# A change to a kernel

A Trainium2 kernel in raw Bass. Each change is traced through the code before it is run; then its result is given, and at the end why.

## The inputs

From the reference program:

~~~python
D_MODEL = 1024
BATCH = 1
SEQ = 1024
DEPTH = 2
DEC_BATCH = 8
DEC_SEQ = 8
PAST_LEN = 8192
PAGE_SIZE = 128
N_EVEN = (DEPTH + 1) // 2
N_ODD = DEPTH // 2
HEAD_DIM = 64
SB_HEADS = 8
SB_WIDTH = SB_HEADS * HEAD_DIM
SB_BLOCK = 128
SSM_WIDTH = D_MODEL // 2
SSM_GROUP = 16
SSM_GROUPS = SSM_WIDTH // SSM_GROUP
SSM_STATE = 64
DIL_PATTERNS = ((128, 1), (512, 4), (2048, 16))
DIL_HEADS = 4
DIL_WIDTH = DIL_HEADS * HEAD_DIM
DIL_BLOCK = 128
ML_HEADS = 4
ML_HEAD_DIM = 128
ML_WIDTH = ML_HEADS * ML_HEAD_DIM
ML_CHUNK = 64
D_FF = 4 * D_MODEL
ROPE_THETA = 10000.0
LN_EPS = 1e-5
DN_ALPHA = (2 * DEPTH) ** 0.25
DN_BETA = (8 * DEPTH) ** -0.25
EVEN_IN = 3 * SB_WIDTH + SSM_WIDTH
EVEN_OUT = SB_WIDTH + SSM_WIDTH
ODD_IN = 3 * len(DIL_PATTERNS) * DIL_WIDTH + 4 * ML_WIDTH + 2 * ML_HEADS
ODD_OUT = DIL_WIDTH + ML_WIDTH
kernel_name = "hybrid_sb_s5_dilated_mlstm_step"
~~~

The reference program's inputs, by name, type and shape:

~~~text
x_prompt: float32 [1, 1024, 1024]
x_sample: float32 [8, 8, 1024]
cache_sb_kv: float32 [1, 640, 128, 2, 8, 64]
state_ssm: float32 [1, 8, 2, 32, 64]
cache_dil0_kv: float32 [1, 8, 128, 2, 4, 64]
cache_dil1_kv: float32 [1, 8, 512, 2, 4, 64]
cache_dil2_kv: float32 [1, 8, 2048, 2, 4, 64]
state_mlstm_c: float32 [1, 8, 4, 128, 128]
state_mlstm_n: float32 [1, 8, 4, 128]
state_mlstm_m: float32 [1, 8, 4]
page_table: int32 [8, 64]
w_in_even: float32 [1, 1024, 2048]
w_out_even: float32 [1, 1024, 1024]
sb_bias: float32 [1, 8]
ssm_lambda_re: float32 [1, 32, 64]
ssm_lambda_im: float32 [1, 32, 64]
ssm_log_dt: float32 [1, 32]
ssm_b_re: float32 [1, 32, 64, 16]
ssm_b_im: float32 [1, 32, 64, 16]
ssm_c_re: float32 [1, 32, 16, 64]
ssm_c_im: float32 [1, 32, 16, 64]
ssm_d: float32 [1, 32, 16]
ssm_w_glu: float32 [1, 512, 512]
w_in_odd: float32 [1, 1024, 4360]
w_out_odd: float32 [1, 768, 1024]
mlstm_b_if: float32 [1, 2, 4]
ln_mix_g: float32 [2, 1024]
ln_mix_b: float32 [2, 1024]
ln_ffn_g: float32 [2, 1024]
ln_ffn_b: float32 [2, 1024]
ffn_w1: float32 [2, 1024, 4096]
ffn_w2: float32 [2, 4096, 1024]
~~~

## The kernel

This version passes the check below. Parts that the changes do not touch are left out, as marked.

~~~python
from contextlib import ExitStack
import numpy as np
import concourse.bass as bass
import concourse.mybir as mybir
F32 = mybir.dt.float32
I32 = mybir.dt.int32
F32R = mybir.dt.float32r
ALU = mybir.AluOpType
ACT = mybir.ActivationFunctionType
AX = mybir.AxisListType
P = 128
SEQ = 1024
# ... lines 13 to 31 left out
class Kernel:
    def __init__(self, nc, io, ctx):
        self.nc, self.io, self.ctx = nc, io, ctx
        self.ident = ctx.enter_context(nc.sbuf_tensor("ident", [P, P], F32))
        self.eps = ctx.enter_context(nc.sbuf_tensor("eps", [P, 1], F32))
        self.sems, self.late = [], []
        self.x = self.xT = None
        self.x_given = [io["x_prompt"][0, t * P:(t + 1) * P, :] for t in range(TT - 1)] + [io["x_sample"].rearrange("b s d -> (b s) d")]
    def new_x(self, name, ctx):
        self.x_at = next_left(self.nc)
        self.x = ctx.enter_context(self.nc.sbuf_tensor(name, [P, TT, D], F32))
    def new_xT(self, name, ctx):
        self.xT_at = next_left(self.nc)
        self.xT = ctx.enter_context(self.nc.sbuf_tensor(name, [P, KD, NT], F32))
    def high_xT(self, name):
        return self.nc.alloc_sbuf_tensor_at(name, [P, KD, NT], F32R, offset=self.xT_at)
    def sem(self, name):
        self.sems.append(self.nc.alloc_semaphore(name))
        return self.sems[-1]
    def late_sem(self, name, value):
        sem = self.nc.alloc_semaphore(name)
        self.late.append((sem, value))
        return sem
# ... lines 55 to 61 stand in the diff
    def part(self, k):
        half = self.pieces[0].shape[1]
        return self.pieces[k // half][:, k % half, :]
class Ahead:
    def __init__(self, K, name, shape, source, side="right", at=None):
        self.K, self.source, self.ctx = K, source, ExitStack()
        if at is None:
            self.w = self.ctx.enter_context(K.nc.sbuf_tensor(name, shape, F32, side=side))
        else:
            self.w = K.nc.alloc_sbuf_tensor_at(name, shape, F32, offset=at)
        self.ready = K.nc.alloc_semaphore(name + "_ld")
    def start(self, sp):
        w = self.w[:, :, :] if len(self.w.shape) == 3 else self.w[:, :].rearrange("p (k n) -> p k n", n=self.source.shape[-1])
        sp.dma_start(w, self.source).then_inc(self.ready, 16)
    def close(self):
        self.ctx.close()
        self.K.sems.append(self.ready)
EXP_AND_LN = 6
def load_exp_and_ln(nc):
    nc.scalar.add_instruction(mybir.InstLoadActFuncSet(name=nc.get_next_instruction_name(), act_func_set_id=EXP_AND_LN,
                                                       engine=mybir.EngineType.Activation, ins=[], outs=[]))
class Chain:
    def __init__(self, eng, sem, base=0):
# ... lines 85 to 93 left out
def turn_and_project(K, T, xH, xL, qT_at, uT_at, I, space):
# ... lines 95 to 98 left out
    with ExitStack() as ctx:
# ... lines 100 to 154 left out
        def copy(eng, which, run, split_tile, split_weights):
            split_tile(eng, 0)
            split_weights(eng, 0)
            split_tile(eng, 1)
            split_weights(eng, 1)
            for i, u in enumerate(units):
                s, kind, f, n0, nn = u
                if kind == "v" and s == 0 and 2 <= f + 1 < TT:
                    split_tile(eng, f + 1)
                if i in split_at:
                    split_weights(eng, split_at[i])
                if i % 2 != which:
                    continue
                eng.wait_ge(done, i + 1)
                if kind == "T" and SLABS[s][1] is T["uT"]:
                    run(by_chunk(T["uT"], 2 * SLABS[s][2] + f)[:, :, n0 // DS:(n0 + nn) // DS],
                        banks[i % NB][:, 0:nn].rearrange("p (k t) -> p t k", t=DS))
                elif kind == "T":
                    run(SLABS[s][1][:, 2 * SLABS[s][2] + f, n0:n0 + nn], banks[i % NB][:, 0:nn])
                elif kind == "v":
                    col = HALF * SLABS[s][2]
                    run(T["v"][0:rows_of(f), f, col:col + HALF], banks[i % NB][0:rows_of(f), 0:HALF])
                else:
# ... lines 178 to 184 stand in the diff
                    if t >= RING:
                        sp.wait_ge(turned, 2 * (t - RING + 1))
                    sp.dma_start(ring[0:rows_of(t), t % RING, :], K.x_given[t]).then_inc(x_loaded[t % RING], 16)
                def load_w(s):
                    if OWNER[s] is not None:
                        sp.wait_ge(done, last[OWNER[s]])
                    sp.dma_start(raw[HOME[s]][:, :, :], w_in[:, :, SLABS[s][0]:SLABS[s][0] + HALF]).then_inc(w_loaded[HOME[s]], 16)
                def store(t, kind):
                    r = rows_of(t)
                    rows = (io["sb_kv_prompt"][0, 0, t * P:(t + 1) * P] if t < TT - 1
                            else io["sb_kv_sample"][0].rearrange("b s c h d -> (b s) c h d")).rearrange("t c h d -> t c (h d)")
                    if kind == "v":
                        for s in range(2):
                            which, n = nth[(s, "v", t, 0, HALF)]
                            sp.wait_ge(copied[which], n)
                        sp.dma_start(rows[:, 1, :], T["v"][0:r, t, :]).then_inc(v_stored, 16)
                    else:
                        which, n = nth[(3, "kn", t, 0, 512)]
                        sp.wait_ge(copied[which], n)
                        sp.dma_start(rows[:, 0, :], kn[0:r, t % 2, :]).then_inc(kn_stored[t % 2], 16)
                load_x(0)
                sp.dma_start(K.ident[:, :], io["c_ident"]).then_inc(ident_loaded, 16)
# ... lines 207 to 351 left out
def stick_both(K, T, I, factors):
# ... lines 353 to 355 left out
    with ExitStack() as ctx:
# ... lines 357 to 379 left out
        wnT = pwT[0:NSMP, 2:4, :].rearrange("p a b -> p (a b)")[:, 0:4 * P].rearrange("p (a b) -> p a b", a=4)
        turn_b = [ctx.enter_context(nc.psum_tensor(f"ss_tk{i}", [P, 4, P], F32)) for i in range(3)]
        zw = ctx.enter_context(nc.psum_tensor("ss_zw", [P, 512], F32))
        zb, wb = zw[:, 0:2 * PAGE], zw[:, 2 * PAGE:4 * PAGE]
        ob = ctx.enter_context(nc.psum_tensor("ss_ob", [P, 512], F32))
        zp = [ctx.enter_context(nc.psum_tensor(f"ss_zp{hh}", [P, 512], F32)) for hh in range(2)]
        to = ctx.enter_context(nc.psum_tensor("ss_to", [P, 512], F32))
        op = to[:, CH:CH + P]
        S = {n: K.sem("ss_" + n) for n in (
            "set", "qbd", "zn", "dve", "wn", "wnt", "wntc", "pvn", "newacc", "k_turned", "logits",
            "share", "kept", "summed", "weights", "w_turned", "wT_ready", "pv_done", "om", "sel", "out", "znc", "nkept", "nsh")}
        k_copied = [K.sem("ss_kca"), K.sem("ss_kcv")]
        p_loaded, p_logits, p_left, p_read, p_summed, p_carried, p_weights, p_turned, p_out, p_kept, p_set, p_seen, p_masks = (
            K.sem("sp_" + n) for n in ("ld", "lg", "left", "read", "sum", "car", "w", "trn", "out", "kept", "set", "seen", "masks"))
        p_copied = [K.sem("sp_tca"), K.sem("sp_tcv")]
        moved = [K.sem("sp_mva"), K.sem("sp_mvv")]
        QBD = 1 + 4
        END = STEPS - 1
        factors.rows_at(pwT_at)
        PAD_BLOCKS = 3 * NB // 4
        width = lambda u: P * (blocks[u // 2][3] - blocks[u // 2][2])
        first = lambda k: blocks[k][3] == blocks[k][1] + 1
# ... lines 402 to 408 stand in the diff
                sp.dma_start(hidden[:, CH - P:CH], io["c_strict"]).then_inc(p_loaded, 16)
                for g in range(2, NSTEP):
                    if g >= SLOTS:
                        sp.wait_ge(S["pv_done"], g - SLOTS + 1)
                    I.pages(sp, g)
                sp.wait_ge(p_out, NB)
                factors.load(sp)
            @block.tensor
            def _(pe):
                def turn_keys(g, j):
                    m = 4 * g + j
                    if m >= 3:
                        pe.wait_ge(k_copied[(m - 3) % 2], (m - 3) // 2 + 1)
                    if j % 2 == 0:
                        pe.wait_ge(kv_loaded[g % SLOTS][j // 2], 32 * (g // SLOTS + 1))
                    for c in range(4):
                        mm = pe.transpose(turn_b[m % 3][:, c, :], kv[g % SLOTS][j // 2][:, j % 2, c * P:(c + 1) * P], K.ident[:, :])
                    mm.then_inc(S["k_turned"], 1)
                def scores(g):
                    for which in range(2):
                        pe.wait_ge(k_copied[which], 2 * g + 2)
                    if g == 0:
# ... lines 431 to 513 left out
                pe.wait_ge(moved[1], 1)
# ... lines 515 to 525 left out
                pe.wait_ge(moved[0], 2)
                pe.wait_ge(moved[1], 2)
# ... lines 528 to 555 left out
            def _(v):
# ... lines 557 to 610 left out
                v.tensor_copy(K.xT[:, 0, :], T["qT"][:, 0, :]).then_inc(moved[1], 1)
# ... lines 612 to 624 left out
                v.tensor_copy(K.xT[:, 2, :], T["qT"][:, 2, :]).then_inc(moved[1], 1)
                v.memset(hidden[:, 0:CH - P], 0.0).then_inc(p_set, 1)
                v.memset(seen[:, 0:CH - P], 1.0).then_inc(p_set, 1)
                v.wait_ge(moved[0], 2)
                v.wait_ge(moved[1], 2)
# ... lines 630 to 721 left out
            def _(a):
# ... lines 723 to 759 left out
                a.activation(K.xT[:, 1, :], T["qT"][:, 1, :], ACT.Copy).then_inc(moved[0], 1)
                a.activation(K.xT[:, 3, :], T["qT"][:, 3, :], ACT.Copy).then_inc(moved[0], 1)
                a.wait_ge(moved[1], 2)
# ... lines 763 to 831 left out
        self.K, self.I = K, I
# ... lines 833 to 990 left out
def state_space(K, T, I, F):
# ... lines 992 to 994 left out
    with ExitStack() as ctx:
# ... lines 996 to 1002 left out
        wg = T["wg"] = nc.alloc_sbuf_tensor_at("gp_wg", [P, 4, 512], F32, offset=wg_at)
        wg_loaded = T["wg_loaded"] = K.sem("gp_ld")
        work = sb("work", [P, 2, LC * SJ * SC])
        h0, last, finals = sb("h0", [P, 2, SJ, DB]), sb("last", [P, 2, SJ]), sb("finals", [P, SJ, DB, 2])
        outp = KT[0:SJ, LC // 2, 0:2, :]
        tiny = F.tmpb[:, :, :].rearrange("p j c -> p (j c)").rearrange("p (r j b) -> p r j b", r=2, j=SJ)
        CA = x_flat[:, 0:2 * LC * SJ * 2 * SC].rearrange("p (r t j c) -> p r t j c", r=2, t=LC, j=SJ)
        ring = K.x[:, TT - 1, :].rearrange("p (a n) -> p a n", a=2)
        h0n, cn = F.h0n, F.cn
        outs = work[0:2 * DB, 0, 0:SJ * P].rearrange("p (j s) -> p j s", j=SJ)
        X = flat2(T["kT"][:, :, :]).rearrange("p (r j k) -> p r j k", r=2, j=SJ)
        H = flat2(T["v"][:, :, :])[:, 0:2 * SJ * NC].rearrange("p (r j k) -> p r j k", r=2, j=SJ)
        W = LC * SJ * SC
        wide = lambda a: a.rearrange("p (t j c) -> p t j c", t=LC, j=SJ)
        wa, wb_ = work[:, 0, :], work[:, 1, :]
        ca, cb = wa, wb_
        G = [g.rearrange("p (r n) -> p r n", r=2) for g in (work[:, 0, 0:2 * QUARTER * NCH],
                                                            cpad[:, :, :, :].rearrange("p r j c -> p (r j c)"))]
        banks = [ctx.enter_context(nc.psum_tensor(f"s5_b{i}", [P, 512], F32)) for i in range(8)]
        xb, kb, tb = banks[0:4], banks[4:6], banks[6:8]
        y_set = [banks[4:7], banks[0:3]]
        S = {n: K.sem("s5_" + n) for n in ("padz", "kz", "caz", "own",
                                           "cturn", "cS", "hturn", "h0", "wturn", "bT", "kd", "KT", "xd", "xc", "cat", "ca",
# ... lines 1026 to 1032 stand in the diff
                sp.dma_start(wg[:, :, :], io["ssm_w_glu"][0].rearrange("(k p) n -> p k n", p=P)).then_inc(wg_loaded, 16)
                sp.wait_ge(S["osem"], 5)
                for r in range(2):
                    sp.dma_start(io["ssm_prompt"][0, 0, r].rearrange("g p -> (g p)").rearrange("(j p) -> j p", p=P), outp[:, r, :]).then_inc(S["sto"], 16)
                sp.dma_start(io["ssm_sample"][0].rearrange("b r g p -> (b r) (g p)").rearrange("q (j s) -> q j s", j=SJ), outs).then_inc(S["sto"], 16)
                T["stored"] = S["sto"]
            @block.gpsimd
            def _(g_):
                g_.memset(CA[:, :, :, :, :].rearrange("p r t j c -> p (r t j c)"), 0.0).then_inc(S["caz"], 1)
                g_.memset(KT[:, :, :, :].rearrange("p t q c -> p (t q c)"), 0.0).then_inc(S["kz"], 1)
                g_.wait_ge(S["h0"], 3)
                g_.wait_ge(S["wturn"], 16)
                g_.wait_ge(S["kd"], 2)
                g_.memset(H[:, :, :, 0:1], 0.0).then_inc(S["Hset"], 1)
                g_.tensor_copy(H[:, 0, :, NCH:NC], h0[:, 0]).then_inc(S["Hset"], 1)
                g_.tensor_copy(H[:, 1, :, NCH:NC], h0[:, 1]).then_inc(S["Hset"], 1)
            @block.scalar
            def _(a):
                def clear(dst, sem):
                    zero = K.ident[:, 0:1].to_broadcast([P, dst.shape[1]])
                    a.activation(dst, zero, ACT.Copy, scale=0.0).then_inc(sem, 1)
                clear(cpad[:, :, :, :].rearrange("p r j c -> p (r j c)"), S["padz"])
                a.wait_ge(S["padz"], 1)
# ... lines 1056 to 1256 left out
                mm.then_inc(S["fturn"], 1)
                pe.wait_ge(S["fin"], 1)
                for q in range(4):
                    if q % 2 == 0:
                        pe.wait_ge(S["osem"], 1 + q)
                    elif q >= 3:
                        pe.wait_ge(S["osem"], q)
                    for jj in range(4):
                        mm = pe.transpose(banks[3 if q % 2 else 7][0:2 * DB, jj * P:(jj + 1) * P],
                                          finals[:, 4 * q + jj].rearrange("p b r -> p (b r)"), K.ident[:, :])
                    mm.then_inc(S["fturn"], 1)
                outputs(3)
def gate_and_project(K, T, ahead):
    nc, io = K.nc, K.io
    GATES = [(0, 1), (1, 2), (3, 3), (6, 2)]
    NG = len(GATES)
    with ExitStack() as ctx:
        sb = lambda name, shape: ctx.enter_context(nc.sbuf_tensor("gp_" + name, shape, F32))
        wg, sq, y = T["wg"], sb("sq", [P, 4, NT]), sb("y", [P, 4, NT])
        banks = [ctx.enter_context(nc.psum_tensor(f"gp_b{i}", [P, 512], F32)) for i in range(8)]
        cubic, sig, gelu, done, gates, fin = (K.sem("gp_" + n) for n in ("cub", "sig", "gelu", "done", "gate", "fin"))
        units = [(s, f) for s in range(NG) for f in range(4)]
# ... lines 1279 to 1285 stand in the diff
                ahead.start(sp)
            @block.vector
            def _(v):
                step = Chain(v, K.sem("gp_dv"))
                def take(s):
                    g, c = uT[:, :, tokens(s)], sq[:, :, tokens(s)]
                    step(v.tensor_tensor(c, g, g, ALU.mult))
                    v.scalar_tensor_tensor(c, c, 1 / GELU_A, g, ALU.add, ALU.mult).then_inc(cubic, 1)
                def weigh(s):
                    v.wait_ge(sig, s + 1)
                    v.tensor_tensor(y[:, :, tokens(s)], uT[:, :, tokens(s)], sq[:, :, tokens(s)], ALU.mult).then_inc(gelu, 1)
                def close(s):
                    for f in range(4):
                        v.wait_ge(gates, 4 * s + f + 1)
                        out = K.xT[:, 4 + f, :].rearrange("p (k t) -> p t k", t=LC)[:, GATES[s][0]:GATES[s][0] + GATES[s][1], :]
                        v.tensor_tensor(out, places(y[:, f, :], s), places(sq[:, f, :], s), ALU.mult).then_inc(fin, 1)
                take(0)
                take(1)
                for s in range(NG):
                    weigh(s)
                    if s + 2 < NG:
                        take(s + 2)
                for s in range(NG):
# ... lines 1309 to 1323 left out
                for i, (s, f) in enumerate(units):
                    if f == 0:
                        pe.wait_ge(gelu, s + 1)
                    if i >= 8:
                        pe.wait_ge(gates, i - 7)
                    for k in range(4):
                        mm = pe.matmul(banks[i % 8][:, 0:GATES[s][1] * NC], wg[:, k, f * P:(f + 1) * P], y[:, k, tokens(s)],
                                       start=(k == 0), stop=(k == 3))
                    mm.then_inc(done, 1)
def project_and_norm(K, tag, weights, kt, residual, gain, bias, high_part, low, ahead, given=None, high_w=None):
    nc, io = K.nc, K.io
    LAG = 2
    with ExitStack() as ctx:
        sb = lambda name, shape: ctx.enter_context(nc.sbuf_tensor(f"{tag}_{name}", shape, F32))
        w = weights.w
        gb, given_gb = sb("gb", [P, 2, D]), sb("ggb", [P, 2, D]) if given else None
        stats, agg, std, rstd = sb("stats", [P, TT, 2, 6]), sb("agg", [P, TT, 2]), sb("std", [P, TT]), sb("rstd", [P, TT])
        out_b = ahead.banks
        turn_b = [ctx.enter_context(nc.psum_tensor(f"{tag}_t{i}", [P, 4, P], F32)) for i in range(4)]
        if high_w:
            low_w = nc.alloc_sbuf_tensor_at(tag + "_wl", [P, kt, D], F32R, offset=high_w.raw_at)
        x_high, x_split, w_high, w_split = (K.sem(f"{tag}_{n}") for n in ("xh", "xs", "wh", "ws"))
        given_loaded = K.sem(f"{tag}_gg")
# ... lines 1347 to 1353 stand in the diff
                    sp.dma_start(K.x[0:rows_of(t), t, :], residual[t]).then_inc(x_loaded[t], 16)
                load(0)
                if given:
                    for n in range(2):
                        sp.dma_start(given_gb[:, n, :], given[n].partition_broadcast(P)).then_inc(given_loaded, 16)
                sp.dma_start(gb[:, 0, :], gain.partition_broadcast(P)).then_inc(gb_loaded, 16)
                sp.dma_start(gb[:, 1, :], bias.partition_broadcast(P)).then_inc(gb_loaded, 16)
                for t in range(1, TT):
                    load(t)
                ahead.start(sp)
                ahead.second(sp)
                for sem, value in K.late:
                    sp.wait_ge(sem, value)
            @block.tensor
            def _(pe):
                def project(t):
                    r = rows_of(t)
                    for c in range(2):
                        u = 2 * t + c
                        if u >= 4:
                            pe.wait_ge(added, u - 3)
                        ts, cs = slice(t * P, t * P + r), slice(c * 512, (c + 1) * 512)
                        if high_w and c == 0:
# ... lines 1377 to 1533 left out
def feed_forward(K, tag, layer, xH, xL, first_w1, gain, bias, rows, behind=None):
# ... lines 1535 to 1540 left out
    with ExitStack() as ctx:
# ... lines 1542 to 1566 left out
        late_kept = K.sem(f"{tag}_tl")
        gb_rows = K.sem(f"{tag}_gbr")
        LAG, LATE = 2, TT - 2
        FULL, UPLAG = (FULL_ROWS, 3) if turn else (TT, 1)
        AFTER, PAIR = 3, NFC - 2
        if turn:
            behind.settle({"w1h": w1h1_at, "w1l": w1l1_at, "w2": w2_at, "h": h_at, "hh": hh_at},
                          [dn_b[2], dn_b[0]], [dn_b[3], dn_b[1]], [up_b[2], up_b[3]])
        def wait_normed(eng, t):
            eng.wait_ge(normed, t + 1)
        def turned_to(t, k):
            return K.xT[:, k, t * P:t * P + rows_of(t)]
        w1_high, w2_high, w1_split, w2_split = (K.sem(f"{tag}_{n}") for n in ("w1h", "w2h", "w1s", "w2s"))
        def steps(body, last):
            def run(eng):
                body(0, 0)
                with eng.Fori(0, NFC // 2 - 1) as i:
                    body(i, 1)
                    body(i, 2)
                body(NFC // 2 - 1, 1)
                if last:
                    last(NFC // 2 - 1, 2)
            return run
# ... lines 1590 to 1596 stand in the diff
                    sp.dma_start(raw[:, :].rearrange("p (k n) -> p k n", k=KD), w1d[:, :, bass.ds(i * (2 * FC) + c * FC, FC)]).then_inc(loaded, 16)
                def load_w2(i, c):
                    sp.dma_start(raw[:, :].rearrange("p (f n) -> p f n", f=KF),
                                 w2d[bass.ds(i * 2 + c, 1)].rearrange("a p f n -> p (a f) n")).then_inc(loaded, 16)
                def body(i, c):
                    if not first(i, c):
                        sp.wait_ge(w1_split, count(i, c, 1, 1))
                        load_w2(i, c - 1)
                    if not first(i, c) and not final(i, c):
                        sp.wait_ge(w2_split, count(i, c, 1))
                        load_w1(i, c + 1)
                def last(i, c):
                    sp.wait_ge(w2_split, count(i, c, 1, -1))
                    load_w2(i, c - 1)
                if turn:
                    with nc.allow_non_contiguous_dma(reason="small"):
                        for n, src in enumerate((gain, bias)):
                            sp.dma_start(gcol[:, n, :], src.rearrange("(k p) -> p k", p=P), allow_slow_non_contiguous=True).then_inc(gb_loaded, 16)
                steps(body, last)(sp)
                sp.wait_ge(up, NFC * UP)
                for n, src in enumerate((gain, bias)):
                    sp.dma_start(gb[:, n, :], src.partition_broadcast(P)).then_inc(gb_rows, 16)
# ... lines 1619 to 2074 left out
def dilated_both(K, G, g, weights, ahead):
# ... lines 2076 to 2082 left out
    before = [tile_tokens(g - 1, t).start >= tile_step(g - 1) for t in range(NTL)]
    with ExitStack() as ctx:
# ... lines 2085 to 2099 left out
        qk_b = [ps(f"q{i}", [P, 512]) for i in range(2)]
        v_b, t_b = ps("v", [P, 512]), ps("t", [P, 4, P])
        z_b, pt_b, ol_b = ps("z", [P, DILH, 2 * P]), ps("pt", [P, 2, 2 * P]), ps("ol", [P, 4, P])
        o_b, l_b = ol_b[:, 0:2, :], ol_b[0:DILH, 2, :]
        ld, qk_done, v_done, products, rotated, v_copied, turned, copied, v_stored, q_kept = (
            K.sem(tag + n) for n in ("ld", "qk", "v", "ab", "rot", "vc", "trn", "cp", "vs", "qkp"))
        mask_ld, logits, z_ready, m_ready, exps, probs, lse_ready, w_turned, pT_ready, out_done, o_copied, l_turned, l_copied, dv, lg = (
            K.sem(tag + n) for n in ("mld", "lgt", "z", "m", "e", "p", "lse", "t", "pT", "o", "oc", "lt", "lc", "dv", "lg"))
        k_stored = [K.sem(tag + "ks0"), K.sem(tag + "ks1")]
        v_loaded = K.sem(tag + "vl")
        x_high, x_split, w_high, w_split, v_high, v_split = (K.sem(tag + n) for n in ("xh", "xs", "wh", "ws", "vh", "vs2"))
        given = lambda t: K.xT[:, :, SEQ:NT] if t == TT - 1 else K.xT[:, :, tile_tokens(g, t)]
        out_p, out_s = io[f"dil{g}_prompt"][0, 0].rearrange("t c h d -> t c (h d)"), io[f"dil{g}_sample"][0].rearrange("b s c h d -> (b s) c (h d)")
        low_key = lambda u: P * (0 if before[u] else 1)
        def stores(t):
            if t == TT - 1:
                return [(slice(0, NSMP), out_s[:, :, :])]
            first = SEQ - min(window, SEQ)
            s = tile_tokens(g, t)
            return [(slice(0, P), out_p[s.start - first:s.stop - first:s.step])] if s.start >= first else []
        k_total, v_total = [0, 0], 0
        k_at = {}
        for t in range(TT):
# ... lines 2123 to 2129 stand in the diff
                sp.dma_start(rope[:, :, :, :], io["c_rope"][g]).then_inc(ld, 16)
                sp.dma_start(mask[:, :], io["c_bandmask"][0 if g - 1 < 2 else 1]).then_inc(mask_ld, 16)
                if ahead is not None:
                    ahead.start(sp)
                for t in range(TT):
                    for part, dst in stores(t):
                        sp.wait_ge(rotated, t + 1)
                        sp.dma_start(dst[:, 0, :], qk[part, t % 2, DW:2 * DW]).then_inc(k_stored[t % 2], 16)
                        sp.wait_ge(v_copied, t + 1)
                        sp.dma_start(dst[:, 1, :], vd[part, t, :] if t < TT - 1 else vds[:, :]).then_inc(v_stored, 16)
                for i in range(2):
                    sp.wait_ge(k_stored[i], k_total[i])
                sp.wait_ge(v_stored, v_total)
            @block.tensor
            def _(pe):
                def project_qk(t):
                    r = rows_of(t)
                    if t >= 2:
                        pe.wait_ge(products, t - 1)
                    pe.wait_ge(x_split, t + 1)
                    for k in range(KD):
                        if t == 0:
# ... lines 2152 to 2367 left out
def last_prompt_and_rows(K, G, weights, next_weights, first_keys):
# ... lines 2369 to 2376 left out
    with ExitStack() as ctx:
        sb = lambda name, shape: ctx.enter_context(nc.sbuf_tensor(tag + name, shape, F32))
        ps = lambda name, shape: ctx.enter_context(nc.psum_tensor(f"{tag}ps_{name}", shape, F32))
        z, pT = sb("z", [P, ZN, DILH, 2 * P]), sb("pT", [P, 2, DILH, 2 * P])
        mask = sb("mask", [P, 2 * P])
        m, sums, rl, lse = (sb(n, [P, ZN, DILH]) for n in ("m", "sums", "rl", "lse"))
        z_b, pt_b, ol_b = ps("z", [P, DILH, 2 * P]), ps("pt", [P, 2, 2 * P]), ps("ol", [P, 4, P])
        o_b, l_b = ol_b[:, 0:2, :], ol_b[0:DILH, 2, :]
        banks = [ps(f"r{i}", [P, 512]) for i in range(4)]
        mask_ld, logits, z_ready, m_ready, exps, probs, lse_ready, w_turned, pT_ready, out_done, o_copied, l_turned, l_copied, own, lg = (
            K.sem(tag + n) for n in ("mld", "lgt", "z", "m", "e", "p", "lse", "t", "pT", "o", "oc", "lt", "lc", "dv", "lg"))
        at = [K.x_at]
        def row(name, shape):
            t = nc.alloc_sbuf_tensor_at("mr_" + name, shape, F32, offset=at[0])
            at[0] += -(-4 * int(np.prod(shape[1:])) // 32) * 32
            return t
        wif, bif, selh = row("wif", [P, KD, 32 + MH]), row("bif", [MH, 2]), row("selh", [MH, MH, P])
        reset, x, l, B, g_, d0 = (row(n, [MH, NT]) for n in ("reset", "x", "l", "B", "g", "d0"))
        gs, before, end_m, ends, one, m_out, wo = (row(n, [MH, NSMP]) for n in ("gs", "bf", "em", "ends", "one", "mo", "wo"))
        R = row("R", [P, NT])
        ld, pe_s, dv, ac, st, zeroed = (K.sem("mr_" + n) for n in ("ld", "pe", "dv", "ac", "st", "zero"))
        keys_done, keys_kept, KEYS = K.sem("mk_dn"), K.sem("mk_kp"), 6
        dv_at = {"decayed": DECAYED}
        def key_bank(j):
# ... lines 2401 to 2407 stand in the diff
                sp.wait_ge(zeroed, 1)
                for a in range(2):
                    col = MC0 + 3 * MW + a * MH
                    sp.dma_start(wif[:, :, 32 * a:32 * a + MH], w_in[:, :, col:col + MH]).then_inc(ld, 16)
                with nc.allow_non_contiguous_dma(reason="a few elements"):
                    sp.dma_start(bif[:, :], io["mlstm_b_if"][0].rearrange("a h -> h a"), allow_slow_non_contiguous=True).then_inc(ld, 16)
                    sp.dma_start(before[:, NCK:NE], io["state_mlstm_m"][0].rearrange("b h -> h b"), allow_slow_non_contiguous=True).then_inc(ld, 16)
                    sp.dma_start(reset[:, :], io["c_reset"]).then_inc(ld, 16)
                    sp.dma_start(selh[:, :, :], io["c_selh"]).then_inc(ld, 16)
                    weights.start(sp)
                    next_weights.start(sp)
                    sp.wait_ge(st, 1)
                    sp.dma_start(io["mlstm_m_prompt"][0].rearrange("b h -> h b"), m_out[:, NCK - 1:NCK], allow_slow_non_contiguous=True).then_inc(ld, 16)
                    sp.dma_start(io["mlstm_m_sample"][0].rearrange("b h -> h b"), m_out[:, NCK:NE], allow_slow_non_contiguous=True).then_inc(ld, 16)
                    sp.dma_start(G["Mrow_kept"], Mrow[:, 0:SEQ]).then_inc(ld, 16)
                sp.wait_ge(ld, 16 * 9)
            @block.tensor
            def _(pe):
                def scores(u):
                    lo_k = low_key(u)
                    if u >= 1:
                        pe.wait_ge(z_ready, u)
# ... lines 2430 to 2629 left out
                            ins = a.activation(z[:, t % ZN, h, lo:], z[:, t % ZN, h, lo:], ACT.Exp, accum_out=sums[:, t % ZN, h:h + 1])
                        ins.then_inc(exps, 1)
                    if 0 <= t - 3 < KEYS:
                        keep_keys(t - 3)
                    if t == 3:
                        softplus()
                    if t == NTL:
                        row_exponents()
COMBINE_KEYS = 5
def dilated_combine(K, tag, oT, lse, cT, slices, beside=None):
    nc, io = K.nc, K.io
    ntok = cT.shape[2]
    with ExitStack() as ctx:
        sb = lambda name, shape: ctx.enter_context(nc.sbuf_tensor(tag + name, shape, F32))
        mx, sel, t = sb("mx", [DILH, ntok]), sb("sel", [P, 2, P]), sb("t", [P, 512])
        ex, w = [sb(f"e{g}", [DILH, ntok]) for g in range(3)], sb("w", [P, ntok])
        banks = [ctx.enter_context(nc.psum_tensor(f"{tag}b{i}", [P, 512], F32)) for i in range(6)]
        ld, dv, e_, wr, br, us, centred, summed, logs, normed = (
            K.sem(tag + n) for n in ("ld", "dv", "e", "wr", "br", "us", "cen", "sum", "log", "nrm"))
        units = [(pair, n0, nn) for n0, nn in slices for pair in range(2)]
        NS, tokens = len(slices), lambda s: slice(slices[s][0], slices[s][0] + slices[s][1])
        if beside:
# ... lines 2652 to 2658 stand in the diff
                    p.tensor_copy(mkT[:, 0:2, :], first_keys[:, :, :]).then_inc(moved, 1)
            @block.sync
            def _(sp):
                if beside:
                    w_next.start(sp)
                for g in range(3):
                    sp.dma_start(sel[32 * g:32 * g + DILH, :, :], io["c_selpair"]).then_inc(ld, 16)
            @block.vector
            def _(v):
                step = Chain(v, dv)
                def centre(s):
                    n = tokens(s)
                    step(v.tensor_tensor(mx[:, n], lse[0][:, n], lse[1][:, n], ALU.max))
                    step(v.tensor_tensor(mx[:, n], mx[:, n], lse[2][:, n], ALU.max))
                    for g in range(3):
                        v.tensor_tensor(lse[g][:, n], lse[g][:, n], mx[:, n], ALU.subtract).then_inc(centred, 1)
                def add(s):
                    n = tokens(s)
                    v.wait_ge(e_, 3 * (s + 1))
                    step(v.tensor_tensor(mx[:, n], ex[0][:, n], ex[1][:, n], ALU.add))
                    v.tensor_tensor(mx[:, n], mx[:, n], ex[2][:, n], ALU.add).then_inc(summed, 1)
                def normalise(s):
                    n = tokens(s)
                    v.wait_ge(logs, s + 1)
                    for g in range(3):
                        v.tensor_tensor(lse[g][:, n], lse[g][:, n], mx[:, n], ALU.subtract).then_inc(normed, 1)
# ... lines 2685 to 2752 left out
def mlstm_project(K, G, first_slab):
# ... lines 2754 to 2785 left out
    with ExitStack() as ctx:
# ... lines 2787 to 2799 left out
        pn, on = sb("pn", [NSMP, DILH, NSMP]), sb("on", [P, 2, NSMP])
# ... lines 2801 to 2805 left out
        gather = sb("gather", [P, QUAD])
        hm = nc.alloc_sbuf_tensor_at("mp_hm", [P, DW], F32, offset=G["qs_at"])
        om = nc.alloc_sbuf_tensor_at("mp_om", [P, 2, DW], F32, offset=K.x_at + 8 * MH * NT)
        m, l, rl, lse = (sb(n, [NSMP, DILH]) for n in ("m", "l", "rl", "lse"))
        c_b = s_bank[0][0:NSMP, :].rearrange("p (h k) -> p h k", h=DILH)
        pT_b = s_bank[0][:, 0:DILH * NSMP].rearrange("p (h k) -> p h k", h=DILH)
        pn_b = s_bank[0][0:NSMP, DILH * NSMP:].rearrange("p (h k) -> p h k", h=DILH)
        n_b = [s_bank[1 + i][0:NSMP, 0:2 * NSMP].rearrange("p (a k) -> p a k", a=2) for i in range(2)]
        o_b = s_bank[1][:, :].rearrange("p (a e) -> p a e", a=2)
        l_b = s_bank[2][0:DILH, 0:NSMP]
        oT_b = s_bank[3][:, 2 * NSMP:4 * NSMP].rearrange("p (a k) -> p a k", a=2)
        on_b = s_bank[3][:, 0:2 * NSMP].rearrange("p (a k) -> p a k", a=2)
        q_out, mask_ld, mult, red, pv = (K.sem("mp_" + n) for n in ("qo", "mk", "mu", "red", "pv"))
        k_ld, q_ld = ([K.sem(f"mp_{n}{i}") for i in range(SETS)] for n in ("kl", "ql"))
        v_ld = [K.sem(f"mp_vl{i}") for i in range(2)]
        raw, centred, exps, scaled, logs, lse_set, turned, l_turned, probs, lse_out, new_out, new_kept, fin, dv = (
            K.sem("mp_" + n) for n in ("raw", "cen", "exp", "scl", "log", "lse", "trn", "ltr", "prb", "lo", "no", "nk", "fin", "dv"))
        cleared, rows_ld, zeroed, masked, gathered = (K.sem("mp_" + n) for n in ("clr", "rld", "zero", "msk", "gat"))
        value_loads = [[[(1, 1)]] * 4, [[(0, 2)], [(1, 3)], [(0, 4)], [(1, 5)]], [[(0, 5 + p), (1, 6 + p)] for p in range(4)]]
        def cached_values(g, b, c):
            if g == 0:
                return vc[:, 1, b * DW:(b + 1) * DW]
            if g == 1:
# ... lines 2829 to 2835 stand in the diff
                    g, b = divmod(n, DB)
                    c = per_class[g]
                    if n >= SETS:
                        sp.wait_ge(mult, n - SETS + 1)
                    sp.dma_start(kc[n % SETS][:, 0:c * DW].rearrange("p (c e) -> p c e", c=c), rows[g][b, :, 0:c, 0, :]).then_inc(k_ld[n % SETS], 16)
                    if b == 0:
                        sp.wait_ge(q_out, 16 * 3)
                    if n >= SETS:
                        sp.wait_ge(red, n - SETS + 1)
                    src = scratch[g][b * DS:(b + 1) * DS, :].rearrange("s e -> (s e)")
                    sp.dma_start(qb[n % SETS], src.partition_broadcast(P)).then_inc(q_ld[n % SETS], 16)
                for g in groups:
                    sp.dma_start(scratch[g], G["qs"][g][:, :]).then_inc(q_out, 16)
                    sp.dma_start(mask[:, g, :], io["c_dmask"][g]).then_inc(mask_ld, 16)
                for n in range(SETS):
                    keys(n)
                sp.wait_ge(cleared, 1)
                for j in range(4):
                    at = slice(QUAD * j, QUAD * (j + 1))
                    sp.dma_start(hm[at, :], io["c_hmask"][0:QUAD, 0:DW]).then_inc(rows_ld, 16)
                    sp.dma_start(gather[at, DS * j:DS * (j + 1)], io["c_sel"][0:QUAD, 0:DS]).then_inc(rows_ld, 16)
                for n in range(SETS, NKV):
                    keys(n)
# ... lines 2859 to 3119 left out
def mlstm_states(K, G, ahead):
# ... lines 3121 to 3131 left out
    with ExitStack() as ctx:
# ... lines 3133 to 3146 left out
        se, spT, shg, snm, sden = rows("e", [NSMP, NSMP]), rows("pT", [NSMP, NSMP]), rows("hg", [NSMP, P]), rows("nm", [NSMP, W]), rows("den", [NSMP, 2])
        oTs, lseTs, cTs = G["oTs"], G["lseTs"], G["cT"][:, :, SEQ:NT]
        dmx, dsel, dt_ = rows("dmx", [DILH, NSMP]), rows("dsel", [DILH, 2, P]), rows("dt", [P, NSMP])
        dex, dw = ([rows(f"{n}{g}", [DILH, NSMP]) for g in range(3)] for n in ("de", "dw"))
        d_ld, d_dv, d_cen, d_e, d_sum, d_log, d_nrm, d_wr, d_br, d_us = (
            K.sem("dd_" + n) for n in ("ld", "dv", "cen", "e", "sum", "log", "nrm", "wr", "br", "us"))
        bank = lambda name, shape: ctx.enter_context(nc.psum_tensor(name, shape, F32))
        s_b, n_b, u_b, h_b = bank("mc_s", [P, MH, P]), bank("mc_n", [P, 2, W]), bank("mc_u", [P, W]), bank("mc_h", [P, P])
        t_b, sn_b = bank("ms_t", [P, 4, P]), bank("ms_sn", [P, 512])
        su_b = [bank(f"ms_u{i}", [P, 3, W]) for i in range(2)]
        ss_b = sn_b[0:NSMP, 0:2 * NSMP].rearrange("p (a k) -> p a k", a=2)
        sv_b = sn_b[0:NSMP, 2 * NSMP:2 * NSMP + 2 * W].rearrange("p (a k) -> p a k", a=2)
        sh_b = sn_b[:, 2 * NSMP + 2 * W:3 * NSMP + 2 * W]
        nTo_b = sn_b[0:DB * MH, 2 * NSMP:2 * NSMP + P]
        ld, sc, ex, er, pr, nd, hr, ht, hc, kwr, ud, cu, dv, fin, c_done, c0 = (
            K.sem("mc_" + n) for n in ("ld", "sc", "ex", "er", "pr", "nd", "hr", "ht", "hc", "kw", "ud", "cu", "dv", "fin", "cd", "c0"))
        sto = K.late_sem("mc_sto", 48)
        n_scaled, masked, dil_kept, m_ld = K.sem("mc_nsc"), K.sem("mc_masked"), K.sem("mc_dk"), [K.sem(f"mc_m{c}") for c in range(RING)]
        s_ld, tin, cin, s_sc, ms_, s_ex, s_pr, s_nd, ur, s_hr, s_ht, s_hc, pre, to, co, s_sto, nin, kr, pd = (
            K.sem("ms_" + n) for n in ("ld", "tin", "cin", "sc", "ms", "ex", "pr", "nd", "ur", "hr", "ht", "hc", "pre",
                                       "to", "co", "sto", "nin", "kr", "pd"))
        qz, wsr, nTr, nk, nTd = (K.sem("ms_" + n) for n in ("qz", "wsr", "nTr", "nk", "nTd"))
# ... lines 3169 to 3175 stand in the diff
                    if c >= RING:
                        sp.wait_ge(ex, MH * (c - RING + 1))
                    sp.dma_start(Mall[:, c % RING], G["Mrow_kept"][:, c * P:(c + 1) * P].partition_broadcast(P)).then_inc(m_ld[c % RING], 16)
                def state(h):
                    if h >= 2:
                        sp.wait_ge(tin, 2 * (h - 1))
                    sp.dma_start(craw[:, h % 2], io["state_mlstm_c"][0, :, h].rearrange("b v k -> v b k")).then_inc(cl[h % 2], 16)
                def keep(h):
                    sp.wait_ge(co, 2 * (h + 1))
                    sp.dma_start(io["mlstm_c_sample"][0, :, h].rearrange("b v k -> v b k"), scs[:, h % 2]).then_inc(st[h % 2], 16)
                sp.dma_start(mask[:, :], io["c_mlmask"]).then_inc(ld, 16)
                running(0)
                sp.dma_start(dsel[:, :, :], io["c_selpair"]).then_inc(d_ld, 16)
                sp.dma_start(nraw[:, :], io["state_mlstm_n"][0].rearrange("b h k -> (b h) k")).then_inc(s_ld, 16)
                sp.dma_start(selh[:, :, :], io["c_selh"]).then_inc(s_ld, 16)
                sp.dma_start(smask[:, :], io["c_mlmask_s"]).then_inc(s_ld, 16)
                sp.dma_start(bmask[:, :], io["c_bmask"]).then_inc(s_ld, 16)
                running(1)
                state(0)
                running(2)
                running(3)
                state(1)
# ... lines 3198 to 3649 left out
            first_keys = sb("mk01", [P, 2, NT])
# ... lines 3651 to 3788 left out
~~~

## The check

Each version is built for the chip and then run in the instruction-level simulator with its race detector on. The run must end, and the outputs must be finite and agree with the reference within bounds. A version can fail by a data race, a semaphore race, a deadlock, NaN or inf, wrong values, a read of memory that it has not written, or a refusal by the build. The simulator fills memory that was never written with NaN and refuses most reads of bytes that still belong to an earlier tile.

## Change 1, to the kernel above

~~~diff
--- before.py
+++ after.py
@@ -55,7 +55,7 @@
     def next_stage(self):
         self.nc.clear_and_free_semaphores(self.sems)
         self.sems = []
-        self.nc.all_engine_barrier()
+        self.nc.all_engine_barrier(sem_only=True)
 class HighWeights:
     def __init__(self, raw_at, first, second):
         self.raw_at, self.pieces = raw_at, (first, second)
@@ -178,7 +178,7 @@
                     if f >= 2:
                         eng.wait_ge(kn_stored[f % 2], 16 * (f // 2))
                     run(kn[0:rows_of(f), f % 2, :], banks[i % NB][0:rows_of(f), :])
-        with nc.Block() as block:
+        with nc.Block(no_gpsimd_drain=True) as block:
             @block.sync
             def _(sp):
                 def load_x(t):
@@ -402,7 +402,7 @@
         tick = lambda g: g + AHEAD
         copier = lambda u: int(first(u // 2))
         copies = lambda which, u: sum(copier(n) == which for n in range(u + 1))
-        with nc.Block() as block:
+        with nc.Block(no_gpsimd_drain=True) as block:
             @block.sync
             def _(sp):
                 sp.dma_start(pbias[:, :], io["sb_bias"][0].partition_broadcast(P)).then_inc(p_loaded, 16)
@@ -1026,7 +1026,7 @@
                                            "tapped", "rin", "pin", "scan", "pback", "Hset", "Hn", "yd", "yc", "lastr", "fin", "fturn", "osem", "sto")}
         pw, m8, E = F.pw, F.m8, F.E
         halves = [(SS * a, slice(SC * a, SC * a + SC)) for a in range(2)]
-        with nc.Block() as block:
+        with nc.Block(no_gpsimd_drain=True) as block:
             @block.sync
             def _(sp):
                 sp.wait_ge(S["tapped"], 1)
@@ -1279,7 +1279,7 @@
         uT = T["uT"]
         tokens = lambda s: slice(GATES[s][0] * NC, (GATES[s][0] + GATES[s][1]) * NC)
         places = lambda x, s: x[:, tokens(s)].rearrange("p (t k) -> p t k", k=NC)
-        with nc.Block() as block:
+        with nc.Block(no_gpsimd_drain=True) as block:
             @block.sync
             def _(sp):
                 sp.wait_ge(T["stored"], 48)
@@ -1347,7 +1347,7 @@
         x_loaded = [K.sem(f"{tag}_x{t}") for t in range(TT)]
         gb_loaded, done, added, steps, agg_ready, std_ready = (K.sem(f"{tag}_{n}") for n in ("gb", "dn", "ad", "dve", "agg", "std"))
         centred, scaled, normed, turned, high, split = (K.sem(f"{tag}_{n}") for n in ("cen", "scl", "nrm", "trn", "high", "low"))
-        with nc.Block() as block:
+        with nc.Block(no_gpsimd_drain=True) as block:
             @block.sync
             def _(sp):
                 def load(t):
@@ -1590,7 +1590,7 @@
         count = lambda i, c, per, extra=0: i * (2 * per) + (c * per + extra)
         first = lambda i, c: isinstance(i, int) and i == 0 and c == 0
         final = lambda i, c: isinstance(i, int) and 2 * i + c == NFC - 1
-        with nc.Block() as block:
+        with nc.Block(no_gpsimd_drain=True) as block:
             @block.sync
             def _(sp):
                 def load_w1(i, c):
@@ -2123,7 +2123,7 @@
             k_total[t % 2] += 16 * len(stores(t))
             k_at[t] = k_total[t % 2]
             v_total += 16 * len(stores(t))
-        with nc.Block() as block:
+        with nc.Block(no_gpsimd_drain=True) as block:
             @block.sync
             def _(sp):
                 sp.dma_start(wv[:, :, :], w_in[:, :, 2 * DW:3 * DW]).then_inc(v_loaded, 16)
@@ -2401,7 +2401,7 @@
             return banks[0 if j in (2, 4) else 3]
         def chunks(ap, n):
             return (ap[:, 0:SEQ].rearrange("p (c t) -> p c t", t=P), ap[:, SEQ:NT].rearrange("p (c t) -> p c t", t=DS))[n]
-        with nc.Block() as block:
+        with nc.Block(no_gpsimd_drain=True) as block:
             @block.sync
             def _(sp):
                 sp.dma_start(mask[:, :], io["c_bandmask"][1]).then_inc(mask_ld, 16)
@@ -2652,7 +2652,7 @@
             mkT, first_keys, w_keys, w_next = beside
             key_b = [ctx.enter_context(nc.psum_tensor(f"{tag}k{i}", [P, 512], F32)) for i in range(2)]
             keys_done, keys_kept, moved = (K.sem(tag + n) for n in ("kd", "kk", "mv"))
-        with nc.Block() as block:
+        with nc.Block(no_gpsimd_drain=True) as block:
             if beside:
                 @block.gpsimd
                 def _(p):
@@ -2829,7 +2829,7 @@
                 at = (b % 2) * per_class[1] + c
                 return vc[:, b // 2 % 2, at * DW:(at + 1) * DW]
             return vc[:, b % 2, c * DW:(c + 1) * DW]
-        with nc.Block() as block:
+        with nc.Block(no_gpsimd_drain=True) as block:
             @block.sync
             def _(sp):
                 def keys(n):
@@ -3169,7 +3169,7 @@
         cl, st = [K.sem("ms_cl0"), K.sem("ms_cl1")], [K.late_sem(f"ms_st{i}", 32) for i in range(2)]
         spread = su_b[0][:, :, :].rearrange("p a b -> p (a b)")
         share_at = lambda pair, g: spread[:, (3 * pair + g) * NSMP:(3 * pair + g + 1) * NSMP]
-        with nc.Block() as block:
+        with nc.Block(no_gpsimd_drain=True) as block:
             @block.sync
             def _(sp):
                 def running(c):
~~~

### Trace

1. Hunks in the diff's order.
   - `next_stage`: `all_engine_barrier()` gains `sem_only=True`. It touches every semaphore in `self.sems` and every engine's arrival.
   - Block of `turn_and_project`: `no_gpsimd_drain=True`.
   - Block of `stick_both`: the same flag.
   - Block of `state_space`: the same flag. Printed Pool work writes `CA`, `KT`, `H`, counted by `caz`, `kz`, `Hset`.
   - Block of `gate_and_project`: the same flag.
   - Block of `project_and_norm`: the same flag.
   - Block of `feed_forward`: the same flag.
   - Block of `dilated_both`: the same flag.
   - Block of `last_prompt_and_rows`: the same flag.
   - Block of `dilated_combine`: the same flag. Printed Pool work is one copy into `mkT`, counted by `moved`.
   - Block of `mlstm_project`: the same flag.
   - Block of `mlstm_states`: the same flag.
   No shape, bank, operand or index changes.

2. `next_stage` runs `self.nc.clear_and_free_semaphores(self.sems)`, then `self.sems = []`, then the barrier. The clear stands before the barrier, so that barrier never ordered earlier increments with the clear. The end of the preceding Block can give that order. By its name, `sem_only` leaves a barrier made of semaphore traffic without an engine drain. The Trainium skill's PSUM page says that a sequencer-only instruction waits only for earlier instructions to be dispatched, and that a standalone completion barrier needs a drain. A barrier of that kind therefore does not prove that a Pool instruction has completed.

3. What remains at a Block's end? The flag names only the gpsimd drain, so the printed text leaves the other four engines' drains as they were. Thus PE, ACT, DVE and SP work is still finished at Block exit. The DMA work that SP starts was never covered by an engine drain; it rests on waits such as `sp.wait_ge(ld, 16 * 9)`, `sp.wait_ge(v_stored, v_total)` and the `K.late` loop, none of which moves. The search narrows to Pool instructions that no one in their own Block waits for.

4. `turn_and_project`, `stick_both`, `project_and_norm`, `feed_forward`, `dilated_both`, `last_prompt_and_rows`, `mlstm_project`, `mlstm_states`, `gate_and_project`: the printed parts show no `@block.gpsimd` body. With no Pool instruction, omitting the drain changes no completion of that Block's own work. Some bodies are left out, so this covers only the printed lines. In `stick_both` the name `moved` is a pair on ACT and DVE: the final counts are `moved[0]` = 2 (chunks 1 and 3) and `moved[1]` = 2 (chunks 0 and 2), and `pe.wait_ge(moved[0], 2)`, `pe.wait_ge(moved[1], 2)` take both totals. No Pool engine takes part there.

5. `state_space`. Pool issues two memsets: `CA` with `caz` = 1 and `KT` with `kz` = 1. It then waits `S["h0"]` at 3, `S["wturn"]` at 16, `S["kd"]` at 2, and issues three writes that bring `Hset` to 3. Could the last copy, `H[:, 1, :, NCH:NC]`, outlive the Block? `H` feeds `outputs(q)` inside this Block, and `finals` and `outp` come after it. The waits on `caz`, `kz` and `Hset` lie in lines 1056 to 1256, which are left out. The chain sits in the middle of the stage, with `outputs(3)` long after, so consumers inside the Block are expected. Nothing printed contradicts that, and this place stays unproved rather than suspect.

6. `dilated_combine` with `beside`. The Pool body is the single line `p.tensor_copy(mkT[:, 0:2, :], first_keys[:, :, :]).then_inc(moved, 1)`. It is the last and only Pool work of the Block. `moved` comes from `K.sem(tag + n)`, so it is in `self.sems` and is cleared by the following `next_stage`.

7. Who waits on `moved` here? The sync body issues `w_next.start(sp)` and three `c_selpair` loads and ends, with no wait on it. In the vector body `centre` uses `centred`, `add` uses `e_` and `summed`, and `normalise` uses `logs` and `normed`; none names `moved`. PE, ACT and the tail of the vector body are in lines 2685 to 2752, left out. On the printed lines the increment reaches no wait, unlike `stick_both`, where every `moved` total has its printed wait.

8. Trace of the end of that Block under this reading. Pool's sequencer dispatches the copy. Its size is 2 × `NT` columns over 128 partitions, and `first_keys` is `[P, 2, NT]`. Formerly Pool drained, so the copy had landed and `moved` stood at 1 before anyone passed the Block end. Now Pool's sequencer reaches the Block end right after dispatch. The other engines pass the Block end while the copy's +1 may still be pending. If it lands after the clear, a freed semaphore begins the next stage at 1, and whichever name reuses it counts one too many.

9. Does the barrier in `next_stage` close this? No: it comes after the clear, and with `sem_only=True` it no longer drains Pool either. The same missing order may leave the bytes of `mkT[:, 0:2]` unordered with a later reader in the mLSTM stages, and it leaves the read of `first_keys` unordered with a reuse of its slot. Those would be data races. Real time favours the copy, since the Block holds several slices of softmax work, so the values would likely be right. A race detector judges order, not timing.

10. Operands and space: no instruction, operand or allocation is added, so a build refusal has no ground in placement or legality. Deadlock: no wait is added, and barrier arrivals stay balanced on all engines. NaN and wrong values would need a lost timing race.

11. Weighing. The riskiest place is the Pool copy in `dilated_combine`, whose completion rested on the drain that both edits remove. The clear of `moved` in `next_stage` against its increment makes a semaphore race the forecast; the data race on `mkT` or `first_keys` ranks second. A wait on `moved` in the unprinted tail would instead make the version pass.

Verdict before the run: it fails with a semaphore race (chance of passing: 36 in 100).

### Result

The version failed with a data race.

~~~text
RaceCondition: Single-core race (core 0)
WRITE(mp_kc) without proper synchronization with prior op READ(mk01) which is Pool instruction #463, but this WRITE is only synchronized with Pool instructions through #462. The current op is SDMA packets on HWDGE queue of SP (qSPDynamicHW) engines 0,1,2,3,4,5,6,7,8,9,10,11,12,13,14,15 (#731 on engine 0).
Prior Instruction I-32009 :  PL TensorCopy out=[dt.float32@mkT_31296_set:[[4352, 128], [1, 2176]]] in=[dt.float32@mk01_set:[[2176, 128], [1, 2176]]]  update:S[dc_mv]++1
Current Instruction I-32249 :  SP DMACopy out=[dt.float32@mp_kc_set+2048:[[4096, 128], [1, 256]]] in=[dt.float32@in_cache_dil0_kv_set+65536:[[512, 128], [1, 256]]] queue=qSPDynamicHW mode=Copy oob_is_err=True cce_op=AluOpType.bypass single_packet=False ant_dge_precooked=True  update:S[mp_kl1]+=16
~~~

## Trying a fix

Step 9 found this fault: Pool #463, I-32009, still reads `mk01` (`first_keys`) when SP's I-32249 loads `mp_kc`, ordered only after Pool #462. The `dilated_combine` flag exposed it. Pool must wait for `dc_mv` = 1 before its Block ends; that also orders the clear.

~~~diff
--- before.py
+++ after.py
@@ -2658,4 +2658,5 @@
                 def _(p):
                     p.tensor_copy(mkT[:, 0:2, :], first_keys[:, :, :]).then_inc(moved, 1)
+                    p.wait_ge(moved, 1)
             @block.sync
             def _(sp):
~~~

The copy's completion raises `moved` to 1, so Pool reaches the Block's end only after the read of `first_keys` and the write of `mkT`; the clear and the `mp_kc` load follow. The count is met by that one copy, and no memory is added. The printed Pool work of `state_space` came earlier in the program and drew no message. The main risk is a left-out Pool tail in the mLSTM stages that this stop hid. Chance of passing: 82 in 100.

The patched version passed the check.

The run confirms that one wait on `moved` in the Pool body ends the reported race and that no other fault shows in the simulator; the patched version was not run on a chip. It cures the fault. Every hunk of the change stays, and Pool gives up only going on past its own copy. No hunk was tested alone, so which one exposed the race is not proven, and no other printed place was shown to need a wait.

## Why change 1 failed

The deciding rule is the Trainium skill's: its PSUM page says that a sequencer-only instruction waits for dispatch, not completion, and its GPSIMD page has a completion count gate only what waits on it. The kernel before the change passes the check and differs only in these flags, so together they took away the order that had protected the copy; that this order was the gpsimd drain is read from the flag's name. The message also shows that no wait in the left-out lines orders the copy before the load.

A chip run (not run) has the same missing order: the load could overwrite keys not yet copied. How likely that is was not measured.

The trace in hindsight. Steps 6 to 8 found the right instruction and the missing wait, and step 9 named "the read of `first_keys` unordered with a reuse of its slot". The error is the ranking in steps 9 and 11: the clear of `moved` was put first because it was taken, without a check, to come first in program order. The message reports the reuse instead.

The printed code offered one half of that pair: `keys(n)` of `mlstm_project` runs for every `n in range(SETS)` with no wait on Pool, and writes `kc`, a buffer of a following stage; where `kc` and `first_keys` lie is not printed. Step 9 stopped at "a reuse" without naming that load.

Step 9 also put `mkT` beside it; the message neither confirms nor refutes a race there. The result does not test step 2's reading of `sem_only=True`. The clear of `moved`, which the run did not report, is ordered in the patched version, since Pool waits for that increment before its Block ends.

To carry over. When a change drops an engine's drain at a Block's end, find each instruction of that engine whose completion nothing waits for. Then look for every later write into the bytes it reads or writes, and every later read of the bytes it writes, as well as the clear of its semaphore.
